# Spatial-gating and retention token mixing, output projection, gated embedding update

A Trainium2 kernel in Tile, and a series of changes to it. Each change is traced through the code, then its result is given.

The kernel runs five passes over sixteen 128-token prompt tiles and one 64-token sample tile: a spatial gating pass (S), two retention passes of two heads each (R), the output projection (C1) and a gated embedding projection (C2). Each operand of the main matmuls is split into a rounded `F32R` part `hi` and a remainder `lo`, and PSUM accumulates products of the parts. A Python `Stream` counts main matmuls and interleaves the generators that do loads, splits, post-processing and stores at fixed counts, which fixes the order in which instructions are written on the five engines named in `tc.manual_schedule`. Weights, `big` operands and short-lived tiles share slots by tag (`W`, `X`, `t1`, `t2` and others). A tile waits for a slot until the readers of an earlier tile have finished, and dependencies between engines are tracked.

## The inputs

The reference program's inputs, by name, type and shape:

~~~text
x_prompt: float32 [1, 2048, 1024]
x_sample: float32 [8, 8, 1024]
state_ret: float32 [1, 8, 4, 128, 128]
p_prompt: float32 [1, 1, 2048, 256]
p_sample: float32 [1, 8, 8, 256]
w_in: float32 [1, 1024, 3584]
w_out: float32 [1, 1024, 1024]
norm_pre: float32 [1, 1024]
norm_post: float32 [1, 1024]
sgu_w: float32 [1, 8, 128, 128]
sgu_b: float32 [1, 8, 128]
sgu_ln: float32 [1, 512]
ret_gn: float32 [1, 512]
w_ple_proj: float32 [1, 256, 1024]
w_ple_gate: float32 [1, 1024, 1024]
~~~

## The kernel

This version passes the check below.

~~~python
import heapq
import math
from contextlib import ExitStack
import numpy as np
import concourse.bacc as bacc
import concourse.bass as bass
import concourse.tile as tile
from concourse import bass_utils, mybir
from concourse._compat import with_exitstack
F32 = mybir.dt.float32
F32R = mybir.dt.float32r
BF16 = mybir.dt.bfloat16
AF = mybir.ActivationFunctionType
ALU = mybir.AluOpType
ENG = mybir.EngineType
P = 128
D = 1024
KD = 8
NT = 16
TS = 64
SB = 8
SL = 8
PAST = 16384
HEADS = 4
DK = 128
G = 8
RMS_EPS = 1e-6
LN_EPS = 1e-5
GELU_C = math.sqrt(2.0 / math.pi)
GELU_A = 0.044715
SAMPLE = NT
GAMMA = [1.0 - 2.0 ** (-5.0 - h) for h in range(HEADS)]
PH_T = 98
PH_S = 108
PH_U = 74
PH_O = 132
LAG_L = 14
LAG_O = 30
LAG_D = 12
LAG_W = 14
WARM = 36
class Stream:
    def __init__(self):
        self.count = 0
        self.live = []
        self.seq = 0
        self.events = []
    def at(self, count, fn):
        self.seq += 1
        heapq.heappush(self.events, (count, self.seq, fn))
    def later(self, lag, fn):
        self.at(self.count + lag, fn)
    def start(self, gen, lag=0):
        self.seq += 1
        item = [self.count + lag, self.seq, gen]
        self.live.append(item)
        return item
    def _step(self, item):
        try:
            lag = next(item[2])
            item[0] = self.count + (lag or 0)
        except StopIteration:
            self.live.remove(item)
    def _due(self):
        while self.events and self.events[0][0] <= self.count:
            heapq.heappop(self.events)[2]()
    def tick(self):
        self.count += 1
        self._due()
        for item in sorted((i for i in self.live if i[0] <= self.count), key=lambda i: (i[0], i[1])):
            self.pe = False
            self._step(item)
            if self.pe:
                break
    def finish(self, item):
        while item in self.live:
            self._step(item)
    def drain(self):
        while self.live or self.events:
            self.tick()
@with_exitstack
def hybrid_step(ctx: ExitStack, tc: tile.TileContext, a: dict):
    nc = tc.nc
    V, S, GP, PE, SY = nc.vector, nc.scalar, nc.gpsimd, nc.tensor, nc.sync
    const = ctx.enter_context(tc.tile_pool(name="const", bufs=1))
    ring = ctx.enter_context(tc.tile_pool(name="ring", bufs=52))
    big = ctx.enter_context(tc.tile_pool(name="big", bufs=10))
    work = ctx.enter_context(tc.tile_pool(name="work", bufs=2))
    ps_main = ctx.enter_context(tc.tile_pool(name="ps_main", bufs=4, space=bass.MemoryType.PSUM))
    ps_side = ctx.enter_context(tc.tile_pool(name="ps_side", bufs=4, space=bass.MemoryType.PSUM))
    dram = ctx.enter_context(tc.tile_pool(name="dram", bufs=1, space=bass.MemoryType.DRAM))
    uid = [0]
    def name(s):
        uid[0] += 1
        return f"{s}_{uid[0]}"
    def wtile(shape, dt=F32):
        return ring.tile(shape, dt, tag="W", name=name("W"))
    def vtile(shape, dt=F32):
        return work.tile(shape, dt, tag="v2", name=name("v2"), bufs=8)
    def xtile(shape, dt=F32):
        return big.tile(shape, dt, tag="X", name=name("X"))
    def t2k(shape, dt=F32):
        return work.tile(shape, dt, tag="t2", name=name("t2"), bufs=10)
    def t1k(shape, dt=F32):
        return work.tile(shape, dt, tag="t1", name=name("t1"), bufs=11)
    def c4k(shape, dt=F32):
        return work.tile(shape, dt, tag="c4", name=name("c4"), bufs=2)
    def tiny(w):
        return work.tile([P, w], F32, tag="tiny", name=name("ti"), bufs=16)
    def zbank():
        return ps_main.tile([P, 512], F32, tag="z", name=name("z"))
    def sbank():
        return ps_side.tile([P, 512], F32, tag="s", name=name("s"))
    f = lambda ap: ap.bitcast(F32)
    specs = dict(npre=[P, KD], mask=[P, HEADS, P], tril=[P, P], cols=[P, 16], sbias=[P, G], sbias_s=[TS, G], mask_s=[TS, TS], maskb=[P, SB])
    cst = {k: const.tile(s, F32, name="c_" + k) for k, s in specs.items()}
    npre, mask, tril, cols, sbias, sbias_s, mask_s, maskb = (cst[k] for k in specs)
    SY.dma_start(out=npre, in_=a["npre"])
    wk = {False: cols[:, 0:4], True: cols[0:TS, 4:8]}
    epsd = {False: cols[:, 8:12], True: cols[0:TS, 12:16]}
    rsall = const.tile([P, NT + 1, 4], F32, name="rsall")
    nhalf = const.tile([P, 2], F32, name="nhalf")
    GP.memset(nhalf, -0.5)
    zero = const.tile([P, P], BF16, name="zero")
    GP.memset(zero, 0.0)
    warm = const.tile([P, 1], F32, name="warm")
    S.activation(out=warm, in_=nhalf[:, 0:1], func=AF.Tanh)
    mixT = [dram.tile([4 if t < NT else 2, P, KD, 32], F32, name=f"mixT{t}") for t in range(NT + 1)]
    x2T = [dram.tile([4 if t < NT else 2, P, KD, 32], F32, name=f"x2T{t}") for t in range(NT + 1)]
    x2d = [dram.tile([P if t < NT else TS, D], F32, name=f"x2d{t}") for t in range(NT + 1)]
    st = Stream()
    np_ = lambda t: TS if t == SAMPLE else P
    def store(dst, src, q=None):
        st.later(LAG_D, lambda: (q or SY).dma_start(out=dst, in_=src))
    def blocks(tile_, src, n):
        nk = src.shape[1] // P
        out = tile_.rearrange("p (b k r) -> p b k r", b=4, r=32)
        V.transpose(out=out.rearrange("p b k r -> p k b r"), in_=src.rearrange("p (k b r) -> p k b r", b=4, r=32))
        return out
    def scatter(dst, src, n, qu=None):
        def go(q):
            (qu or SY).dma_start(
                out=dst[q].rearrange("(b c) k r -> c b k r", b=4), in_=src[32 * q : 32 * q + 32]
            )
        for q in range(n // 32):
            st.later(LAG_D + 3 * q, lambda q=q: go(q))
    def mm(out, l, r, start, stop):
        st.pe = True
        PE.matmul(out, lhsT=l, rhs=r, start=start, stop=stop)
    def weight_pass(specs):
        table, steps = {}, []
        for spec in specs:
            cell = []
            def load(spec=spec, cell=cell):
                raw = wtile([P, 512])
                SY.dma_start(out=raw, in_=spec[2])
                cell.append(raw)
            def high(spec=spec, cell=cell):
                raw, sc = cell[0], spec[3]
                hi = wtile([P, 512], F32R)
                if sc is None:
                    S.copy(out=hi, in_=raw)
                else:
                    S.activation(out=hi, in_=raw, func=AF.Copy, scale=sc)
                cell.append(hi)
            def low(spec=spec, cell=cell):
                (raw, hi), sc = cell, spec[3]
                lo = wtile([P, 512], F32R)
                if sc is None:
                    V.tensor_tensor(out=lo, in0=raw, in1=f(hi), op=ALU.subtract)
                else:
                    V.scalar_tensor_tensor(out=lo, in0=raw, scalar=sc, in1=f(hi), op0=ALU.mult, op1=ALU.subtract)
                table[spec[0], spec[1]] = (hi, lo)
                cell.clear()
            steps.append((load, high, low))
        return table, steps
    def fill(steps, counts):
        for (load, high, low), c in zip(steps, counts):
            st.at(c - LAG_W, load)
            st.at(c, high)
            st.at(c + 3, low)
    def in_specs(groups):
        return [(g, k, a["w_in"][g, k], npre[:, k : k + 1]) for g in groups for k in range(KD)]
    def split_cols(raw, t, eng):
        if t == SAMPLE:
            cat = xtile([P, KD, P], F32R)
            hi, lo, ops = cat[:, :, 0:TS], cat[:, :, TS:P], (cat,)
        else:
            hi, lo = ops = xtile([P, KD, P], F32R), xtile([P, KD, P], F32R)
        if len(raw.shape) == 4:
            hi, lo = (o.rearrange("p k (a r) -> p a k r", r=32) for o in (hi, lo))
        S.copy(out=hi, in_=raw)
        yield 5
        eng.tensor_tensor(out=lo, in0=raw, in1=f(hi), op=ALU.subtract)
        return ops
    def load_xT(t):
        raw = xtile([P, KD, TS if t == SAMPLE else P])
        SY.dma_start(out=raw, in_=(a["xsT"] if t == SAMPLE else a["xT"][t]))
        return raw
    def load_tok(t):
        raw = xtile([P, D])
        SY.dma_start(out=raw[0 : np_(t)], in_=(a["xs"] if t == SAMPLE else a["x"][t]))
        return raw
    def main_mms(t, ops, table, g, ks, bank):
        out = []
        n = len(ks)
        for i, k in enumerate(ks):
            first, last = i == 0, i == n - 1
            if t == SAMPLE:
                out.append(lambda k=k, first=first: mm(bank[0], ops[0][0][:, k, :], table[g, k][0], first, False))
                out.append(lambda k=k, last=last: mm(bank[0], ops[0][0][:, k, :], table[g, k][1], False, last))
            else:
                out.append(lambda k=k, first=first: mm(bank[0], ops[0][0][:, k, :], table[g, k][0], first, False))
                out.append(lambda k=k: mm(bank[0], ops[0][0][:, k, :], table[g, k][1], False, False))
                out.append(lambda k=k, last=last: mm(bank[0], ops[0][1][:, k, :], table[g, k][0], False, last))
        return out
    def result_of(t, bank):
        yield 1
        if t != SAMPLE:
            return bank
        c = t2k([TS, 512])
        S.copy(out=c, in_=bank[TS:P, :])
        yield 3
        V.tensor_tensor(out=c, in0=bank[0:TS, :], in1=c, op=ALU.add)
        yield 3
        return c
    def rms_scale(out, ssq, n, scale):
        GP.tensor_scalar(out=out, in0=ssq, scalar1=scale, scalar2=RMS_EPS, op0=ALU.mult, op1=ALU.add)
        GP.tensor_tensor(out=out, in0=out, in1=nhalf[0:n, 0:1], op=ALU.pow)
    sgu = {}
    def sgu_weights():
        raw = xtile([P, G, P])
        SY.dma_start(out=raw, in_=a["sguT"])
        yield 20
        V.tensor_tensor(out=raw, in0=raw, in1=tril.unsqueeze(1).broadcast_to([P, G, P]), op=ALU.mult)
        hi, lo = c4k([P, G, P], F32R), c4k([P, G, P], F32R)
        yield 6
        S.copy(out=hi, in_=raw)
        yield 5
        V.tensor_tensor(out=lo, in0=raw, in1=f(hi), op=ALU.subtract)
        sgu["w"] = (hi, lo)
    def sgu_norm():
        lnw = work.tile([P, 512], F32, tag="lc", name="lnw", bufs=1)
        SY.dma_start(out=lnw, in_=a["sgu_ln"])
        sgu["ln"] = lnw
    def sgu_weights_sample():
        raw = t2k([TS, G, TS])
        SY.dma_start(out=raw, in_=a["sguT_s"])
        yield 16
        V.tensor_tensor(out=raw, in0=raw, in1=mask_s.unsqueeze(1).broadcast_to([TS, G, TS]), op=ALU.mult)
        sgu["ws"] = raw
    def gelu(src, t):
        n = np_(t)
        rs = rsall[0:n, t, 0:1]
        g = t2k([P, 512])[0:n]
        S.activation(out=g, in_=src, func=AF.Square, scale=rs)
        yield 4
        V.tensor_scalar(out=g, in0=g, scalar1=GELU_A, scalar2=1.0, op0=ALU.mult, op1=ALU.add)
        V.scalar_tensor_tensor(out=g, in0=src, scalar=rs, in1=g, op0=ALU.mult, op1=ALU.mult)
        yield 5
        S.activation(out=g, in_=g, func=AF.Tanh, scale=GELU_C)
        yield 4
        V.scalar_tensor_tensor(out=g, in0=g, scalar=1.0, in1=src, op0=ALU.add, op1=ALU.mult)
        return g
    sbatch = {}
    su_ = {}
    def s_post(t, part, bank):
        n = np_(t)
        src = yield from result_of(t, bank)
        rsh, s2 = rsall[0:n, t, 1:2], rsall[0:n, t, 2:3]
        b = t // 4
        if part == 0:
            w = yield from gelu(src, t)
            stt = tiny(6)[0:n]
            V.bn_stats(out=stt, in_=w)
            mv = tiny(2)[0:n]
            V.bn_aggr(out=mv, in_=stt)
            yield 5
            fc = tiny(1)[0:n]
            GP.tensor_tensor(out=fc, in0=mv[:, 1:2], in1=rsall[0:n, t, 3:4], op=ALU.add)
            GP.tensor_tensor(out=fc, in0=fc, in1=nhalf[0:n, 0:1], op=ALU.pow)
            yield 6
            V.tensor_scalar(out=w, in0=w, scalar1=mv[:, 0:1], scalar2=fc, op0=ALU.subtract, op1=ALU.mult)
            yield 2
            GP.tensor_tensor(out=w, in0=w, in1=sgu["ln"][0:n], op=ALU.mult)
            yield 7
            if t == SAMPLE:
                store(a["o_sguv"], w)
                sbatch["v", b] = w
            else:
                if t % 4 == 0:
                    sbatch["v", b] = tuple(
                        [[vtile([P, 2, 4, 64], F32R) for _ in range(4)] for _ in range(2)]
                    )
                his, los = sbatch["v", b]
                for q in range(4):
                    o = his[q][:, :, t % 4, :]
                    i = w.rearrange("p (g c) -> p g c", g=G)[:, 2 * q : 2 * q + 2, :]
                    S.copy(out=o, in_=i)
                    yield 1
                    GP.tensor_tensor(out=los[q][:, :, t % 4, :], in0=i, in1=f(o), op=ALU.subtract)
        elif part == 1:
            su_[t] = yield from gelu(src, t)
        else:
            th = t2k([P, 512])[0:n]
            S.activation(out=th, in_=src, func=AF.Tanh, scale=rsh)
            yield 4
            V.scalar_tensor_tensor(out=th, in0=th, scalar=1.0, in1=src, op0=ALU.add, op1=ALU.mult)
            if t == SAMPLE:
                uu = t2k([TS, 512])
            else:
                if t % 2 == 0:
                    sbatch["u", t // 2] = xtile([P, 2, 512])
                uu = sbatch["u", t // 2][:, t % 2, :]
            while t not in su_:
                yield 1
            V.scalar_tensor_tensor(out=uu, in0=su_.pop(t), scalar=s2, in1=th, op0=ALU.mult, op1=ALU.mult)
            if t == SAMPLE:
                st.start(sgu_sample(uu), 40)
            elif t % 4 == 3:
                st.start(sgu_batch(b), 40)
    def sgu_batch(b):
        whi, wlo = sgu["w"]
        vh, vl = sbatch.pop(("v", b))
        us = [sbatch.pop(("u", 2 * b + j)) for j in range(2)]
        for q in range(4):
            ps = sbank().rearrange("p (g t c) -> p g t c", g=2, t=4)
            for j in range(2):
                g = 2 * q + j
                mm(ps[:, j], whi[:, g, :], vh[q][:, j], True, False)
                yield 0
                mm(ps[:, j], whi[:, g, :], vl[q][:, j], False, False)
                yield 0
                mm(ps[:, j], wlo[:, g, :], vh[q][:, j], False, True)
                yield 0
            yield 1
            for j in range(2):
                g = 2 * q + j
                for h in range(2):
                    u = us[h][:, :, 64 * g : 64 * g + 64]
                    V.scalar_tensor_tensor(
                        out=u, in0=ps[:, j, 2 * h : 2 * h + 2, :], scalar=sbias[:, g : g + 1], in1=u,
                        op0=ALU.add, op1=ALU.mult,
                    )
        for h in range(2):
            yield 2
            for i in range(2):
                bt = blocks(t2k([P, 512]), us[h][:, i, :], P)
                scatter(mixT[4 * b + 2 * h + i][:, :, 0:4, :], bt, P)
                yield 2
    def sgu_sample(uu):
        v = sbatch.pop(("v", SAMPLE // 4))
        ps = sbank()
        for g in range(G):
            c = slice(64 * g, 64 * g + 64)
            mm(ps[0:TS, c], sgu["ws"][:, g, :], v[:, c], True, True)
            yield 0
        yield 1
        for g in range(G):
            c = slice(64 * g, 64 * g + 64)
            V.scalar_tensor_tensor(
                out=uu[:, c], in0=ps[0:TS, c], scalar=sbias_s[:, g : g + 1], in1=uu[:, c], op0=ALU.add, op1=ALU.mult
            )
        scatter(mixT[SAMPLE][:, :, 0:4, :], blocks(t2k([TS, 512]), uu, TS), TS)
    def rms_of_x(t, tok):
        n = np_(t)
        junk = xtile([P, D])[0:n]
        acc = tiny(1)[0:n]
        S.activation(out=junk, in_=tok[0:n], func=AF.Square, accum_out=acc)
        yield 6
        r = rsall[0:n, t, 0:1]
        GP.tensor_scalar(out=acc, in0=acc, scalar1=1.0 / D, scalar2=RMS_EPS, op0=ALU.mult, op1=ALU.add)
        GP.tensor_tensor(out=r, in0=acc, in1=nhalf[0:n, 0:1], op=ALU.pow)
        GP.tensor_scalar(out=rsall[0:n, t, 3:4], in0=acc, scalar1=4.0 * LN_EPS, scalar2=None, op0=ALU.mult)
        GP.tensor_scalar(out=rsall[0:n, t, 1:2], in0=r, scalar1=0.5, scalar2=None, op0=ALU.mult)
        GP.tensor_tensor(out=rsall[0:n, t, 2:3], in0=rsall[0:n, t, 1:2], in1=rsall[0:n, t, 1:2], op=ALU.mult)
    ret = {}
    def r_qk(t, pr, bank):
        base = st.count - 24
        n = np_(t)
        smp = t == SAMPLE
        src = (yield from result_of(t, bank))[0:n]
        rs = rsall[0:n, t, 0:1]
        cs = ret.pop(("cs", t))
        v8 = src.rearrange("p (x c) -> p x c", c=64)
        t1, t2 = t2k([P, 4, 2, 64])[0:n], t2k([P, 4, 2, 64])[0:n]
        cosb = cs[0:n, 0:64].unsqueeze(1).broadcast_to([n, 8, 64])
        sinb = cs[0:n, 64:128].unsqueeze(1).broadcast_to([n, 8, 64])
        V.scalar_tensor_tensor(out=t1.rearrange("p x y c -> p (x y) c"), in0=v8, scalar=rs, in1=cosb, op0=ALU.mult, op1=ALU.mult)
        V.scalar_tensor_tensor(out=t2.rearrange("p x y c -> p (x y) c"), in0=v8, scalar=rs, in1=sinb, op0=ALU.mult, op1=ALU.mult)
        yield 6
        qk = t2k([P, 4, 2, 64])[0:n]
        GP.tensor_tensor(out=qk[:, :, 0, :], in0=t1[:, :, 0, :], in1=t2[:, :, 1, :], op=ALU.subtract)
        GP.tensor_tensor(out=qk[:, :, 1, :], in0=t1[:, :, 1, :], in1=t2[:, :, 0, :], op=ALU.add)
        qk = qk.rearrange("p x y c -> p x (y c)")
        w = wk[smp][:, 2 * pr : 2 * pr + 2].unsqueeze(2).broadcast_to([n, 2, P])
        GP.tensor_tensor(out=qk[:, 2:4, :], in0=qk[:, 2:4, :], in1=w, op=ALU.mult)
        ret["k", t] = qk
        yield 10
        bt = blocks(t2k([P, 512])[0:n], qk.rearrange("p x c -> p (x c)"), n)
        qkT = dram.tile([n // 32, P, 4, 32], F32, tag=f"qkT{n}", name=name("qkT"), bufs=4)
        scatter(qkT, bt, n)
        yield max(0, base + PH_T - LAG_L - st.count)
        raw = t2k([P, n // 32, 4, 32])
        SY.dma_start(out=raw, in_=qkT.rearrange("a p k r -> p a k r"))
        yield LAG_L
        T = t2k([P, 4, n])
        S.copy(out=T.rearrange("p k (a r) -> p a k r", r=32), in_=raw)
        ret["T", t] = (T, st.count + 3)
    def r_vg(t, pr, bank):
        n = np_(t)
        base = st.count - 48
        src = (yield from result_of(t, bank))[0:n]
        rs, rsh = rsall[0:n, t, 0:1], rsall[0:n, t, 1:2]
        v = t1k([P, 2, P])[0:n]
        S.activation(out=v.rearrange("p h e -> p (h e)"), in_=src[:, 0:256], func=AF.Copy, scale=rs)
        g = t1k([P, 256])[0:n]
        S.activation(out=g, in_=src[:, 256:512], func=AF.Tanh, scale=rsh)
        yield 4
        V.scalar_tensor_tensor(out=g, in0=g, scalar=1.0, in1=src[:, 256:512], op0=ALU.add, op1=ALU.mult)
        yield 2
        GP.tensor_tensor(out=g, in0=g, in1=ret["gn"][0:n, 256 * pr : 256 * pr + 256], op=ALU.mult)
        yield max(0, base + PH_U - st.count)
        yield from (r_sample if t == SAMPLE else r_tile)(t, pr, v, g)
    def r_scores(t, msk):
        n = np_(t)
        while ("T", t) not in ret or st.count < ret["T", t][1]:
            yield 2
        T = ret["T", t][0]
        ps = sbank()[0:n, 0 : 2 * n].rearrange("p (h c) -> p h c", h=2)
        for h in range(2):
            mm(ps[:, h, :], T[:, 2 + h, :], T[:, h, :], True, True)
            yield 0
        yield 1
        s = t1k([P, 2, n])[0:n]
        V.tensor_tensor(out=s, in0=ps, in1=msk, op=ALU.mult)
        ret["S", t] = s
    def r_norm(t, pr, ps, g):
        n = np_(t)
        smp = t == SAMPLE
        yield 1
        stt = tiny(12).rearrange("p (h s) -> p h s", h=2)[0:n]
        mv = tiny(4).rearrange("p (h s) -> p h s", h=2)[0:n]
        for h in range(2):
            V.bn_stats(out=stt[:, h, :], in_=ps[:, h, :])
        for h in range(2):
            V.bn_aggr(out=mv[:, h, :], in_=stt[:, h, :])
        yield 3
        hs = slice(2 * pr, 2 * pr + 2)
        fc = tiny(2)[0:n]
        GP.tensor_tensor(out=fc, in0=mv[:, :, 1], in1=epsd[smp][:, hs], op=ALU.add)
        GP.tensor_tensor(out=fc, in0=fc, in1=nhalf[0:n], op=ALU.pow)
        GP.tensor_scalar(out=fc, in0=fc, scalar1=rsall[0:n, t, 1:2], scalar2=None, op0=ALU.mult)
        yield 6
        o = t1k([P, 2, P])[0:n]
        for h in range(2):
            V.tensor_scalar(
                out=o[:, h, :], in0=ps[:, h, :], scalar1=mv[:, h, 0:1], scalar2=fc[:, h : h + 1],
                op0=ALU.subtract, op1=ALU.mult,
            )
        yield 3
        GP.tensor_tensor(out=o, in0=o, in1=g.rearrange("p (h e) -> p h e", h=2), op=ALU.mult)
        yield 4
        bt = blocks(t1k([P, 256])[0:n], o.rearrange("p h e -> p (h e)"), n)
        scatter(mixT[t][:, :, 4 + 2 * pr : 6 + 2 * pr, :], bt, n)
    def r_tile(t, pr, v, g):
        base = st.count - PH_U
        qk = ret.pop(("k", t))
        pu = sbank()[:, 0:256].rearrange("p (h e) -> p h e", h=2)
        for h in range(2):
            mm(pu[:, h, :], qk[:, 2 + h, :], v[:, h, :], True, True)
            yield 0
        yield 1
        old = ret.pop("st", None)
        new = t1k([P, 2, P])
        if t == 0:
            S.copy(out=new, in_=pu)
        else:
            for h in range(2):
                V.scalar_tensor_tensor(
                    out=new[:, h, :], in0=old[:, h, :], scalar=GAMMA[2 * pr + h] ** P, in1=pu[:, h, :],
                    op0=ALU.mult, op1=ALU.add,
                )
        if t == NT - 1:
            yield 2
            for h in range(2):
                S.mul(out=new[:, h, :], in_=new[:, h, :], mul=GAMMA[2 * pr + h] ** -P)
            store(a["o_stp"][:, 2 * pr : 2 * pr + 2, :], new)
        else:
            ret["st"] = new
        yield max(0, base + PH_S - st.count)
        yield from r_scores(t, mask[:, 2 * pr : 2 * pr + 2, :])
        T = ret.pop(("T", t))[0]
        yield max(0, base + PH_O - st.count)
        s = ret.pop(("S", t))
        po = sbank()[:, 0:256].rearrange("p (h e) -> p h e", h=2)
        for h in range(2):
            if t > 0:
                mm(po[:, h, :], T[:, h, :], old[:, h, :], True, False)
                yield 0
            mm(po[:, h, :], s[:, h, :], v[:, h, :], t == 0, True)
            yield 0
        yield from r_norm(t, pr, po, g)
    def r_sample_state(pr):
        ret["maskq"] = wtile([P, SB, TS])
        SY.dma_start(out=ret["maskq"], in_=a["maskq"])
        for h in range(2):
            sts, split = [], []
            for q in range(2):
                s = wtile([P, 4, P])
                SY.dma_start(out=s, in_=a["state"][2 * pr + h, q])
                yield 20
                S.mul(out=s, in_=s, mul=GAMMA[2 * pr + h] ** SL)
                sts.append(s)
                for j in range(2):
                    c = wtile([P, 2, 2, P], F32R)
                    i = s[:, 2 * j : 2 * j + 2, :]
                    S.copy(out=c[:, :, 0, :], in_=i)
                    yield 3
                    V.tensor_tensor(out=c[:, :, 1, :], in0=i, in1=f(c[:, :, 0, :]), op=ALU.subtract)
                    split.append(c)
            yield 4
            ret["sst", h] = (sts, split)
    def masked_queries(qs):
        out = []
        for q in range(2):
            z = wtile([P, 4, 2, TS], F32R)
            for i in range(2):
                GP.tensor_tensor(
                    out=z[:, :, i, :],
                    in0=f(qs[:, i, :]).unsqueeze(1).broadcast_to([P, 4, TS]),
                    in1=ret["maskq"][:, 4 * q : 4 * q + 4, :],
                    op=ALU.mult,
                )
            out.append(z)
            yield 4
        return out
    def r_sample(t, pr, v, g):
        yield from r_scores(t, mask_s.unsqueeze(1).broadcast_to([TS, 2, TS]))
        T, qk = ret.pop(("T", t))[0], ret.pop(("k", t))
        zs = []
        for h in range(2):
            qs = wtile([P, 2, TS], F32R)
            S.copy(out=qs[:, 0, :], in_=T[:, h, :])
            yield 2
            V.tensor_tensor(out=qs[:, 1, :], in0=T[:, h, :], in1=f(qs[:, 0, :]), op=ALU.subtract)
            zs.append((yield from masked_queries(qs)))
        yield LAG_O
        s = ret.pop(("S", t))
        po = sbank().rearrange("p (h s e) -> p h s e", h=2, s=2)
        for h in range(2):
            split = ret["sst", h][1]
            for b in range(SB):
                z = zs[h][b // 4][:, b % 4].rearrange("p s r -> p (s r)")
                mm(po[:, h], z, split[b // 2][:, b % 2], b == 0, b == SB - 1)
                yield 0
                if b == 0:
                    mm(po[0:TS, h, 0, :], s[:, h, :], v[:, h, :], False, False)
                    yield 0
        yield 1
        o = t2k([TS, 2, 2, P])
        S.copy(out=o, in_=po[TS:P])
        yield 3
        V.tensor_tensor(out=o, in0=po[0:TS], in1=o, op=ALU.add)
        V.tensor_tensor(out=o[:, :, 0, :], in0=o[:, :, 0, :], in1=o[:, :, 1, :], op=ALU.add)
        yield from r_norm(t, pr, o[:, :, 0, :], g)
        kc, vc = wtile([P, 2, P], F32R), wtile([P, 4, P], F32R)
        k = qk[:, 2:4, :]
        S.copy(out=kc[0:TS], in_=k)
        S.copy(out=vc[0:TS, 0:2, :], in_=v)
        S.copy(out=vc[TS:P, 0:2, :], in_=v)
        yield 6
        V.tensor_tensor(out=kc[TS:P], in0=k, in1=f(kc[0:TS]), op=ALU.subtract)
        V.tensor_tensor(out=vc[0:TS, 2:4, :], in0=v, in1=f(vc[0:TS, 0:2, :]), op=ALU.subtract)
        yield 4
        def by_batch(n, i, q):
            z = wtile([P, 4, P], F32R)[0:n]
            GP.tensor_tensor(
                out=z,
                in0=f(vc[0:n, i, :]).unsqueeze(1).broadcast_to([n, 4, P]),
                in1=maskb[0:n, 4 * q : 4 * q + 4].unsqueeze(2).broadcast_to([n, 4, P]),
                op=ALU.mult,
            )
            return z.rearrange("p b e -> p (b e)")
        todo = [(h, q) for h in range(2) for q in range(2)]
        vz = {}
        for h, q in todo:
            vz[h, q] = []
            for n, i in ((P, h), (TS, 2 + h)):
                vz[h, q].append(by_batch(n, i, q))
                yield 8
        for h, q in todo:
            pu = sbank()
            zh, zl = vz.pop((h, q))
            mm(pu, kc[:, h, :], zh, True, False)
            yield 0
            mm(pu, kc[0:TS, h, :], zl, False, True)
            yield 1
            sts = ret["sst", h][0][q]
            flat = sts.rearrange("p b e -> p (b e)")
            V.tensor_tensor(out=flat, in0=pu, in1=flat, op=ALU.add)
            store(a["o_sts"][2 * pr + h, q], sts)
            yield 10
    class Unit:
        def __init__(self, kind, tiles, tables, pr=None):
            self.kind, self.tiles, self.tab, self.pr = kind, tiles, tables, pr
            self.raw, self.ops = {}, {}
            self.first = False
        def load(self):
            for t in self.tiles:
                if self.kind in ("S", "R"):
                    self.raw[t] = load_xT(t)
                    if self.kind == "R":
                        if t == SAMPLE:
                            st.start(r_sample_state(self.pr))
                        cs = work.tile([P, P], F32, tag="cs", name=name("cs"), bufs=3)
                        SY.dma_start(out=cs[0 : np_(t)], in_=a["cs"][t, 0 : np_(t)])
                        ret["cs", t] = cs
                    else:
                        self.raw["tok", t] = load_tok(t)
                else:
                    src = mixT if self.kind == "C1" else x2T
                    raw = xtile([P, np_(t) // 32, KD, 32])
                    SY.dma_start(out=raw, in_=src[t].rearrange("a p k r -> p a k r"))
                    self.raw[t] = raw
                    if self.kind == "C2":
                        p = t1k([P, 2, P])[:, :, 0 : np_(t)]
                        SY.dma_start(out=p, in_=(a["psT"] if t == SAMPLE else a["pT"][t]))
                        self.raw["p", t] = p
        def prep(self):
            for t in self.tiles:
                if self.kind in ("S", "R"):
                    self.ops[t] = yield from split_cols(self.raw[t], t, GP if self.kind == "S" else V)
                    if self.kind == "S":
                        yield 2
                        yield from rms_of_x(t, self.raw["tok", t])
                        if t == SAMPLE:
                            st.start(sgu_weights_sample())
                else:
                    if self.kind == "C2":
                        p = self.raw["p", t]
                        if t == SAMPLE:
                            pc = t1k([P, 2, P], F32R)
                            S.copy(out=pc[:, :, 0:TS], in_=p)
                            yield 2
                            V.tensor_tensor(out=pc[:, :, TS:P], in0=p, in1=f(pc[:, :, 0:TS]), op=ALU.subtract)
                            self.ops["p", t] = (pc,)
                        else:
                            ph, pl = t1k([P, 2, P], F32R), t1k([P, 2, P], F32R)
                            S.copy(out=ph, in_=p)
                            yield 2
                            V.tensor_tensor(out=pl, in0=p, in1=f(ph), op=ALU.subtract)
                            self.ops["p", t] = (ph, pl)
                    self.ops[t] = yield from split_cols(self.raw.pop(t), t, V)
        def begin(self):
            t = self.tiles[0]
            if self.kind == "C1":
                self.raw["tok", t] = load_tok(t)
            elif self.kind == "C2":
                x2 = xtile([P, D])[0 : np_(t)]
                SY.dma_start(out=x2, in_=x2d[t])
                self.raw["x2", t] = x2
        def main(self):
            kind, seq = self.kind, []
            def group(t, ops, g, ks, post, new_bank=zbank):
                bank = [None]
                mms = main_mms(t, ops, self.tab, g, ks, bank)
                first = mms[0]
                def begin():
                    bank[0] = new_bank()
                    first()
                out = [(c, None) for c in [begin] + mms[1:]]
                out[-1] = (out[-1][0], lambda: st.start(post(bank[0])))
                return out
            opsof = lambda key: _Lazy(self.ops, key)
            if kind == "S":
                for part in range(3):
                    per = [
                        group(t, opsof(t), part, range(KD), lambda b, t=t, part=part: s_post(t, part, b),
                              sbank if self.first and part == 1 else zbank)
                        for t in self.tiles
                    ]
                    if len(per) == 1:
                        seq += per[0]
                    else:
                        for k in range(KD):
                            for p in per:
                                seq += p[3 * k : 3 * k + 3]
            elif kind == "R":
                t, pr = self.tiles[0], self.pr
                seq += group(t, opsof(t), 3 + 2 * pr, range(KD), lambda b: r_qk(t, pr, b))
                seq += group(t, opsof(t), 4 + 2 * pr, range(KD), lambda b: r_vg(t, pr, b))
            elif kind == "C1":
                t = self.tiles[0]
                n = np_(t)
                acc = {}
                def post(g, bank):
                    src = (yield from result_of(t, bank))[0:n]
                    if g == 0:
                        acc["a"] = tiny(2)[0:n]
                    acc[g] = src
                    junk = t2k([P, 512])[0:n]
                    S.activation(out=junk, in_=src, func=AF.Square, accum_out=acc["a"][:, g : g + 1])
                    if g == 1:
                        yield 5
                        r = tiny(1)[0:n]
                        GP.tensor_tensor(out=r, in0=acc["a"][:, 0:1], in1=acc["a"][:, 1:2], op=ALU.add)
                        rms_scale(r, r, n, 1.0 / D)
                        yield 6
                        x2 = self.raw["tok", t][0:n]
                        for j in range(2):
                            c = slice(512 * j, 512 * j + 512)
                            w = t2k([P, 512])[0:n]
                            V.scalar_tensor_tensor(
                                out=w, in0=acc[j], scalar=r, in1=ret["npost"][0:n, c], op0=ALU.mult, op1=ALU.mult
                            )
                            yield 3
                            GP.tensor_tensor(out=x2[:, c], in0=x2[:, c], in1=w, op=ALU.add)
                        store(x2d[t], x2, S)
                        yield 12
                        bt = blocks(c4k([P, D])[0:n], x2, n)
                        scatter(x2T[t], bt, n, S)
                for g in range(2):
                    seq += group(t, opsof(t), g, range(KD), lambda b, g=g: post(g, b))
            else:
                t = self.tiles[0]
                n = np_(t)
                th = {}
                def post_gate(g, bank):
                    src = (yield from result_of(t, bank))[0:n]
                    w = t2k([P, 512])[0:n]
                    S.activation(out=w, in_=src, func=AF.Tanh, scale=0.5)
                    th[g] = w
                def post_ple(g, bank):
                    src = (yield from result_of(t, bank))[0:n]
                    while g not in th:
                        yield 1
                    yield 1
                    x2 = self.raw["x2", t]
                    c = slice(512 * g, 512 * g + 512)
                    V.scalar_tensor_tensor(out=th[g], in0=th[g], scalar=1.0, in1=src, op0=ALU.add, op1=ALU.mult)
                    V.scalar_tensor_tensor(out=x2[:, c], in0=th[g], scalar=0.5, in1=x2[:, c], op0=ALU.mult, op1=ALU.add)
                    store((a["o_ys"] if t == SAMPLE else a["o_y"][t])[:, c], x2[:, c])
                for g in range(2):
                    seq += group(t, opsof(t), ("g", g), range(KD), lambda b, g=g: post_gate(g, b))
                    seq += group(t, opsof(("p", t)), ("p", g), range(2), lambda b, g=g: post_ple(g, b))
            return seq
    class _Lazy:
        def __init__(self, d, k):
            self.d, self.k = d, k
        def __getitem__(self, i):
            return self.d[self.k] if i == 0 else None
    order = list(range(8)) + [SAMPLE] + list(range(8, NT))
    tabS, fillS = weight_pass(in_specs([1, 0, 2]))
    class Remap:
        def __getitem__(self, gk):
            return tabS[[1, 0, 2][gk[0]], gk[1]]
    tabR, stepsR = [], []
    for pr in range(2):
        tb, fl = weight_pass(in_specs([3 + 2 * pr, 4 + 2 * pr]))
        tabR.append(tb)
        stepsR.append(fl)
    tabC1, stepsC1 = weight_pass([(g, k, a["w_out"][g, k], None) for g in range(2) for k in range(KD)])
    c2 = []
    for g in range(2):
        c2 += [(("g", g), k, a["w_gate"][g, k], None) for k in range(KD)]
        c2 += [(("p", g), k, a["w_ple"][g, k], None) for k in range(2)]
    tabC2, stepsC2 = weight_pass(c2)
    unitsS = [Unit("S", [0, 1], Remap())] + [Unit("S", [t], Remap()) for t in order[2:]]
    unitsS[0].first = True
    unitsR = [[Unit("R", [t], tabR[pr], pr) for t in order] for pr in range(2)]
    unitsC1 = [Unit("C1", [t], tabC1) for t in order]
    unitsC2 = [Unit("C2", [t], tabC2) for t in order]
    units = unitsS + unitsR[0] + unitsR[1] + unitsC1 + unitsC2
    def length(u):
        if u.first:
            return 144
        full = u.tiles[0] != SAMPLE
        return {"S": 72 if full else 48, "R": 48 if full else 32, "C1": 48 if full else 32, "C2": 60 if full else 40}[u.kind]
    begin, c = {}, 0
    for u in units:
        begin[u] = c
        c += length(u)
    with tc.manual_schedule(engines={ENG.PE, ENG.SP, ENG.Activation, ENG.DVE, ENG.Pool}):
        idle = sbank()
        for _ in range(WARM):
            PE.matmul(idle[:, 0:P], lhsT=zero, rhs=zero, start=True, stop=True)
        u0 = units[0]
        for t in u0.tiles:
            u0.raw[t] = xtile([P, KD, P])
            u0.ops[t] = (xtile([P, KD, P], F32R), xtile([P, KD, P], F32R))
        def x_load(t, q):
            s = slice(2 * q, 2 * q + 2)
            SY.dma_start(out=u0.raw[t][:, s, :], in_=a["xT"][t, :, s, :])
        def x_split(t, q):
            s = slice(2 * q, 2 * q + 2)
            hi, lo = u0.ops[t]
            S.copy(out=hi[:, s, :], in_=u0.raw[t][:, s, :])
            GP.tensor_tensor(out=lo[:, s, :], in0=u0.raw[t][:, s, :], in1=f(hi[:, s, :]), op=ALU.subtract)
        for q in range(4):
            for j in range(2):
                x_load(u0.tiles[j], q)
                fillS[2 * q + j][0]()
                x_split(u0.tiles[j], q)
                fillS[2 * q + j][1]()
                fillS[2 * q + j][2]()
        def first_rms(t):
            tok = load_tok(t)
            st.start(rms_of_x(t, tok), 10)
        for j in range(16):
            st.at(5 * j, fillS[8 + j][0])
            st.at(5 * j + 14, fillS[8 + j][1])
            st.at(5 * j + 17, fillS[8 + j][2])
        st.at(14, lambda: first_rms(0))
        st.at(26, lambda: first_rms(1))
        st.at(36, sgu_norm)
        for j, key in enumerate(list(specs)[1:]):
            st.at(44 + 4 * j, lambda key=key: SY.dma_start(out=cst[key], in_=a[key]))
        st.start(sgu_weights(), 96)
        first8 = lambda u2: [begin[u2] + 12 * j for j in range(8)]
        fill(stepsR[0], [begin[unitsS[-1]] + 8 + 4 * j for j in range(8)] + [begin[unitsS[-1]] + 40 + 5 * j for j in range(8)])
        for steps, us in ((stepsR[1], unitsR[0]), (stepsC1, unitsR[1])):
            fill(steps, first8(us[-3]) + [begin[us[-1]] + 6 + 6 * j for j in range(8)])
        fill(stepsC2, [begin[unitsC1[-7]] + 40 * j for j in range(8)] + [begin[unitsC1[-1]] + c for c in (8, 14, *range(20, 68, 6), 70, 76)])
        for i, u in enumerate(units):
            if i + 2 < len(units):
                if i == 0:
                    st.at(60, units[1].load)
                    st.at(110, units[2].load)
                else:
                    units[i + 2].load()
            nxt = None
            if i + 1 < len(units):
                nxt = st.start(units[i + 1].prep(), 90 if i == 0 else 0)
            if u is unitsR[0][0]:
                ret["gn"] = work.tile([P, 512], F32, tag="lc", name="gnw", bufs=1)
                SY.dma_start(out=ret["gn"], in_=a["ret_gn"])
            if u is unitsC1[0]:
                ret["npost"] = c4k([P, D])
                SY.dma_start(out=ret["npost"], in_=a["npost"])
            assert st.count == begin[u]
            u.begin()
            for c, hook in u.main():
                c()
                if hook:
                    hook()
                st.tick()
            if nxt:
                st.finish(nxt)
        st.drain()
def host_layout(x_prompt, x_sample, state_ret, p_prompt, p_sample, w_in, w_out, norm_pre, norm_post,
                sgu_w, sgu_b, sgu_ln, ret_gn, w_ple_proj, w_ple_gate):
    c = np.ascontiguousarray
    A = lambda v: np.asarray(v)
    x = A(x_prompt)[0].reshape(NT, P, D)
    xs = A(x_sample).reshape(TS, D)
    arr = {}
    arr["x"] = c(x)
    arr["xs"] = c(xs)
    arr["xT"] = c(x.reshape(NT, P, KD, P).transpose(0, 3, 2, 1))
    arr["xsT"] = c(xs.reshape(TS, KD, P).transpose(2, 1, 0))
    w = A(w_in)[0]
    groups = [w[:, 0:512], w[:, 512:1024], w[:, 1024:1536]]
    for pr in range(2):
        q0, k0, v0, g0 = (1536 + 512 * i + 256 * pr for i in range(4))
        groups.append(np.concatenate([w[:, q0 : q0 + 256], w[:, k0 : k0 + 256]], axis=1))
        groups.append(np.concatenate([w[:, v0 : v0 + 256], w[:, g0 : g0 + 256]], axis=1))
    arr["w_in"] = c(np.stack([g.reshape(KD, P, 512) for g in groups]))
    cols2 = lambda m: c(A(m)[0].reshape(-1, P, 2, 512).transpose(2, 0, 1, 3))
    arr["w_out"], arr["w_gate"], arr["w_ple"] = cols2(w_out), cols2(w_ple_gate), cols2(w_ple_proj)
    arr["npre"] = c(A(norm_pre)[0].reshape(KD, P).T)
    rep = lambda v: c(np.tile(A(v)[0][None], (P, 1)))
    arr["npost"], arr["sgu_ln"], arr["ret_gn"] = rep(norm_post), rep(sgu_ln), rep(ret_gn)
    sw = A(sgu_w)[0]
    arr["sguT"] = c(sw.transpose(2, 0, 1))
    arr["sguT_s"] = c(np.tile(sw[:, :SL, :SL].transpose(2, 0, 1), (SB, 1, SB)))
    sb = A(sgu_b)[0]
    arr["sbias"] = c(sb.T)
    arr["sbias_s"] = c(np.tile(sb[:, :SL].T, (SB, 1)))
    s0 = A(state_ret)[0]
    arr["state"] = c(s0.reshape(2, 4, HEADS, DK, DK).transpose(2, 0, 3, 1, 4))
    arr["pT"] = c(A(p_prompt)[0, 0].reshape(NT, P, 2, P).transpose(0, 3, 2, 1))
    arr["psT"] = c(A(p_sample)[0].reshape(TS, 2, P).transpose(2, 1, 0))
    return arr
def constants():
    arr = {}
    ex = -np.arange(64, dtype=np.float32) / np.float32(64)
    inv = (10000.0 ** ex.astype(np.float64)).astype(np.float32)
    cs = np.zeros((NT + 1, P, P), np.float32)
    for t in range(NT + 1):
        pos = np.arange(P) + P * t if t < NT else PAST + np.arange(P) % SL
        ang = (pos.astype(np.float32)[:, None] * inv[None]).astype(np.float64)
        cs[t, :, 0:64], cs[t, :, 64:128] = np.cos(ang), np.sin(ang)
    arr["cs"] = cs
    j = np.arange(P)
    gam = np.array(GAMMA)
    tril = (j[:, None] <= j[None, :]).astype(np.float32)
    arr["tril"] = tril
    arr["mask"] = (tril[:, None, :] * gam[None, :, None] ** -P).astype(np.float32)
    s = np.arange(TS)
    same = s[:, None] // SL == s[None, :] // SL
    arr["mask_s"] = (same & (s[:, None] <= s[None, :])).astype(np.float32)
    arr["maskb"] = (j[:, None] % TS // SL == np.arange(SB)[None]).astype(np.float32)
    arr["maskq"] = np.ascontiguousarray(np.broadcast_to(arr["maskb"].T[None, :, 0:TS], (P, SB, TS)))
    cols = np.zeros((P, 16), np.float64)
    for o, (idx, cl, more) in enumerate(((j, P, P), (j % SL, SL, 0))):
        cols[:, 4 * o : 4 * o + 4] = gam[None] ** (more + cl - 1.0 - idx[:, None]) * DK ** -0.5
        cols[:, 8 + 4 * o : 12 + 4 * o] = LN_EPS / gam[None] ** (2.0 * (idx[:, None] - cl + 1.0))
    arr["cols"] = cols.astype(np.float32)
    return arr
OUTS = {
    "o_y": (NT, P, D),
    "o_ys": (TS, D),
    "o_stp": (DK, HEADS, DK),
    "o_sts": (HEADS, 2, DK, 4, DK),
    "o_sguv": (TS, 512),
}
def kernel(**inputs):
    arrays = host_layout(**inputs)
    arrays.update(constants())
    nc = bacc.Bacc("TRN2", target_bir_lowering=False, num_devices=1)
    aps = {}
    for k, v in arrays.items():
        aps[k] = nc.dram_tensor(k, v.shape, mybir.dt.from_np(v.dtype), kind="ExternalInput").ap()
    for k, shp in OUTS.items():
        aps[k] = nc.dram_tensor(k, shp, F32, kind="ExternalOutput").ap()
    with tile.TileContext(nc) as tc:
        hybrid_step(tc, aps)
    if not nc.is_finalized():
        nc.finalize()
    res = bass_utils.run_bass_kernel_spmd(nc, [arrays], core_ids=[0])
    out = res.results[0]
    y = np.asarray(out["o_y"]).reshape(1, NT * P, D)
    ys = np.asarray(out["o_ys"]).reshape(SB, SL, D)
    stp = np.ascontiguousarray(np.asarray(out["o_stp"]).transpose(1, 0, 2))[None, None]
    sts = np.asarray(out["o_sts"]).transpose(1, 3, 0, 2, 4).reshape(SB, HEADS, DK, DK)[None]
    v = np.asarray(out["o_sguv"]).reshape(1, SB, SL, 512)
    return y, ys, stp, np.ascontiguousarray(sts), v
~~~

## The check

Each version is built for the chip and then run in the instruction-level simulator with its race detector on. The run must end, and the outputs must be finite and agree with the reference within bounds. A version can fail by a data race (a PSUM bank conflict among them), a semaphore race, a deadlock, NaN or inf, wrong values, a read of memory that it has not written, or a refusal by the build. The simulator fills memory that was never written with NaN and refuses most reads of bytes that still belong to an earlier tile. Tile gives a tile its slot at its first write; tiles of one tag take their slots in the order in which the code first writes them, while other ready work may be reordered; a deadlock over slots is found when the kernel is built.

## Change 1, to the kernel above

~~~diff
--- before.py
+++ after.py
@@ -83,7 +83,7 @@
     nc = tc.nc
     V, S, GP, PE, SY = nc.vector, nc.scalar, nc.gpsimd, nc.tensor, nc.sync
     const = ctx.enter_context(tc.tile_pool(name="const", bufs=1))
-    ring = ctx.enter_context(tc.tile_pool(name="ring", bufs=52))
+    ring = ctx.enter_context(tc.tile_pool(name="ring", bufs=48))
     big = ctx.enter_context(tc.tile_pool(name="big", bufs=10))
     work = ctx.enter_context(tc.tile_pool(name="work", bufs=2))
     ps_main = ctx.enter_context(tc.tile_pool(name="ps_main", bufs=4, space=bass.MemoryType.PSUM))
@@ -102,7 +102,7 @@
     def t2k(shape, dt=F32):
         return work.tile(shape, dt, tag="t2", name=name("t2"), bufs=10)
     def t1k(shape, dt=F32):
-        return work.tile(shape, dt, tag="t1", name=name("t1"), bufs=11)
+        return work.tile(shape, dt, tag="t1", name=name("t1"), bufs=9)
     def c4k(shape, dt=F32):
         return work.tile(shape, dt, tag="c4", name=name("c4"), bufs=2)
     def tiny(w):
~~~

The change cuts the `ring` pool from 52 to 48 buffers and the `t1` tag from 11 to 9. Two things are to be checked: whether 48 `W` slots hold every `hi` and `lo` of `tabS` together with the raw tile that the last `low` still reads, and whether nine `t1` slots cover the tiles that `r_vg`, `r_tile` and `r_norm` keep alive across overlapping units.

`in_specs([1, 0, 2])` gives 24 specs, and `table` keeps a `hi` and a `lo` for each: 48 `W` tiles, all read by every S unit up to tile 15. When the last `low` runs, 24 `hi`, 23 `lo` and its own `raw` fill the 48 slots, and its `lo` is a 49th tile. That same `scalar_tensor_tensor` reads `raw`, so `raw` cannot leave first.

The other 47 leave only after tile 15's matmuls. Unit 0's part 2 needs the missing `lo` at `k` = 7, so `u0.ops` keeps four of the ten `X` slots and the bank that `sbatch["u", 0]` is computed from never completes. Tile 15's operands are `X` tiles first written after `sbatch["u", 0]`. They are never written, and no `W` slot returns.

Nine `t1` slots are a second fault, met later in the R units: when tile 8's `o` is due, `v` and `g` of the sample, `g` and `new` of tile 8, `v`, `g` and `new` of tile 9, and `v` and `g` of tile 10 hold all nine. Unit 0 stops before that.

Verdict: it deadlocks.

Result: the version deadlocked.

~~~text
DeadlockException: Deadlock detected!
Tile W_109_539 (needed by I-540, InstTensorScalarPtr from kernel.py::172) is waiting for a slot of tag 'W' of pool 'ring' (bufs=48); all of that tag's slots are held by W_103_507, W_104_517, W_105_527, W_106_531, W_10_194, W_12_201, W_13_203, W_15_210, W_16_212, W_18_219, W_19_221, W_21_228, W_22_230, W_24_237, W_25_239, W_27_246, W_28_248, W_30_255, W_31_257, W_37_281, W_40_290, W_41_294, W_43_301, W_44_305, W_49_317, W_50_321, W_52_333, W_53_337, W_57_349, W_58_353, W_60_360, W_61_369, W_64_379, W_66_385, W_70_397, W_71_404, W_73_413, W_74_418, W_80_435, W_83_444, W_86_455, W_88_463, W_90_47 [cut]
[cut]
~~~

## Change 2, to the kernel above

~~~diff
--- before.py
+++ after.py
@@ -102,7 +102,7 @@
     def t2k(shape, dt=F32):
         return work.tile(shape, dt, tag="t2", name=name("t2"), bufs=10)
     def t1k(shape, dt=F32):
-        return work.tile(shape, dt, tag="t1", name=name("t1"), bufs=11)
+        return work.tile(shape, dt, tag="t1", name=name("t1"), bufs=9)
     def c4k(shape, dt=F32):
         return work.tile(shape, dt, tag="c4", name=name("c4"), bufs=2)
     def tiny(w):
~~~

The change cuts the `t1` tag from 11 buffers to 9 and leaves every other pool alone. Two things are to be checked: whether nine slots cover `v`, `g`, `new`, `s`, `o` and the transposed block across overlapping `R` units without a wait on later work, and whether the `p`, `ph`, `pl` and `pc` tiles loaded ahead for `C2` units fit the same nine.

With the sample's 32-count R unit at count 0, tiles 8, 9 and 10 begin at 32, 80 and 128. Tile 10's `v` and `g` are written at 177. The `po` matmuls of the sample and tile 8 alternate on PE, which puts tile 8's `V.tensor_scalar` into `o` at 182 and the sample's at 185. At 182 nine `t1` tiles are live: the sample's `v`, `g`; tile 8's `g`, `new`; tile 9's `v`, `g`, `new`; tile 10's `v`, `g`.

Tile 8's `o` is a tenth. `tc.manual_schedule` lists `ENG.DVE`, so Vector work keeps its written order behind this write. The sample's `v` waits for the subtraction into `vc`, its `g` for its own `o`, and tile 8's `g` for this `o`. Tile 8's `new` and tile 9's `v` and `g` wait for tile 9's `s` and `o`, tile 9's `new` for tile 10's `new`, and tile 10's pair for its `s` and `o`. All are later Vector writes, so no slot returns.

`C2` peaks at six: two `p`, two `ph`, two `pl`. That fits nine but is never reached.

Verdict: it deadlocks.

Result: the version deadlocked.

~~~text
DeadlockException: Deadlock detected!
Tile t1_764_4290 (needed by I-4291, InstTensorScalarPtr from kernel.py::457) is waiting for a slot of tag 't1' of pool 'work' (bufs=9); all of that tag's slots are held by t1_682_3908, t1_683_3910, t1_703_4001, t1_721_4085, t1_733_4136, t1_734_4138, t1_743_4210, t1_760_4274, t1_761_4276.
If the tiles on a line above must be live at the same time, raise bufs= for their tag or give some of them another tag.
  line 927, in kernel: with tile.TileContext(nc) as tc:
~~~

## Change 3, to the kernel above

~~~diff
--- before.py
+++ after.py
@@ -152,11 +152,11 @@
         for spec in specs:
             cell = []
             def load(spec=spec, cell=cell):
-                raw = wtile([P, 512])
-                SY.dma_start(out=raw, in_=spec[2])
-                cell.append(raw)
+                lo = wtile([P, 512], F32R)
+                SY.dma_start(out=f(lo), in_=spec[2])
+                cell.append(lo)
             def high(spec=spec, cell=cell):
-                raw, sc = cell[0], spec[3]
+                raw, sc = f(cell[0]), spec[3]
                 hi = wtile([P, 512], F32R)
                 if sc is None:
                     S.copy(out=hi, in_=raw)
@@ -502,8 +502,6 @@
             yield 0
         yield from r_norm(t, pr, po, g)
     def r_sample_state(pr):
-        ret["maskq"] = wtile([P, SB, TS])
-        SY.dma_start(out=ret["maskq"], in_=a["maskq"])
         for h in range(2):
             sts, split = [], []
             for q in range(2):
@@ -525,15 +523,12 @@
         out = []
         for q in range(2):
             z = wtile([P, 4, 2, TS], F32R)
-            for i in range(2):
-                GP.tensor_tensor(
-                    out=z[:, :, i, :],
-                    in0=f(qs[:, i, :]).unsqueeze(1).broadcast_to([P, 4, TS]),
-                    in1=ret["maskq"][:, 4 * q : 4 * q + 4, :],
-                    op=ALU.mult,
-                )
+            GP.memset(f(z), 0.0)
             out.append(z)
-            yield 4
+        yield 4
+        for b in range(SB):
+            c = slice(SL * b, SL * b + SL)
+            V.tensor_copy(out=out[b // 4][:, b % 4, :, c], in_=f(qs[:, :, c]))
         return out
     def r_sample(t, pr, v, g):
         yield from r_scores(t, mask_s.unsqueeze(1).broadcast_to([TS, 2, TS]))
@@ -901,7 +896,6 @@
     same = s[:, None] // SL == s[None, :] // SL
     arr["mask_s"] = (same & (s[:, None] <= s[None, :])).astype(np.float32)
     arr["maskb"] = (j[:, None] % TS // SL == np.arange(SB)[None]).astype(np.float32)
-    arr["maskq"] = np.ascontiguousarray(np.broadcast_to(arr["maskb"].T[None, :, 0:TS], (P, SB, TS)))
     cols = np.zeros((P, 16), np.float64)
     for o, (idx, cl, more) in enumerate(((j, P, P), (j % SL, SL, 0))):
         cols[:, 4 * o : 4 * o + 4] = gam[None] ** (more + cl - 1.0 - idx[:, None]) * DK ** -0.5
~~~

The change loads each weight into an `F32R` tile through a float32 view, keeps a separate output tile in `low`, and builds masked queries by memset and block copies without `maskq`. Two things are to be checked: whether `in0=raw` in `low`, now an `F32R` operand, delivers the full float32 weight, and whether every element of `z` is either zeroed or copied from its own batch's columns.

`load` writes float32 bytes through `f(lo)`, and `f` is only `ap.bitcast(F32)`, so both dtypes name the same four bytes and the DMA rounds nothing. Here the rounding belongs to an engine's `F32R` output, as in `S.copy(out=hi, in_=raw)`. `low` unpacks that tile as `raw` and reads it as an input, and the Vector page of the Trainium skill gives FP32 internal compute, so `raw` enters the subtraction with its low bits. The result goes to a new `wtile([P, 512], F32R)`. `table` holds `hi` and this `lo`, both engine-rounded; the loaded tile never reaches `mm`.

`GP.memset(f(z), 0.0)` covers all 512 elements of each `z`, and the constant 0.0 has nothing to round. For `b` from 0 to 7, `c` is columns 8b to 8b + 7, and the copy fills both halves of block `b % 4` in `out[b // 4]`. Each of the eight blocks is filled once, from its own batch's columns, and all else stays 0.0. The copies follow the memset and the writes of `qs` on the same tiles, and `mm` reads `z` after them. With `maskq` gone from host and kernel, no line reads it.

Verdict: it passes the check.

Result: the version passed the check.
